# A change to a kernel

A Trainium2 kernel in Tile. Each change is traced through the code before it is run; then its result is given, and at the end why.

## The inputs

From the reference program:

~~~python
D_MODEL = 1024
BATCH = 1
SEQ = 512
DEPTH = 2
GRID_W = 64
CTX_LEN = 256
N_MIXERS = 2
NORM_EPS = 1e-6
DN_QK_HEADS = 8
DN_V_HEADS = 16
DN_HEAD_K = 128
DN_HEAD_V = 128
DN_KEY_DIM = DN_QK_HEADS * DN_HEAD_K
DN_VAL_DIM = DN_V_HEADS * DN_HEAD_V
DN_CONV_DIM = 2 * DN_KEY_DIM + DN_VAL_DIM
DN_CONV_K = 5
DN_CHUNK = 64
DN_IN_DIM = DN_CONV_DIM + DN_VAL_DIM + 4 * DN_V_HEADS
DT_MIN = 0.001
DT_MAX = 0.1
ATT_Q_HEADS = 8
ATT_KV_HEADS = 2
ATT_HEAD_DIM = 128
ATT_Q_DIM = ATT_Q_HEADS * ATT_HEAD_DIM
ATT_KV_DIM = ATT_KV_HEADS * ATT_HEAD_DIM
ATT_IN_DIM = ATT_Q_DIM + 2 * ATT_KV_DIM + ATT_Q_DIM
ATT_BLOCK = 128
ROPE_THETA = 10000.0
N_DN_LAYERS = (DEPTH + N_MIXERS - 1) // N_MIXERS
N_ATT_LAYERS = DEPTH // N_MIXERS
kernel_name = 'hybrid_deltanet_gqa_dit'
F32 = jnp.float32
_drawn_inputs = setup_inputs
def setup_inputs(seed: int = 0) -> dict:
    key = jax.random.key(seed)
    ks = jax.random.split(key, 20)
    nrm = lambda k, shape, scale: jax.random.normal(k, shape, F32) * scale
    d = D_MODEL
    n_dn, n_att = N_DN_LAYERS, N_ATT_LAYERS
    a_log = jnp.log(jax.random.uniform(ks[8], (n_dn, 2, DN_V_HEADS), F32, 1.0, 16.0))
    dt = jnp.exp(jax.random.uniform(ks[9], (n_dn, 2, DN_V_HEADS), F32, math.log(DT_MIN), math.log(DT_MAX)))
    dt_bias = dt + jnp.log(-jnp.expm1(-dt))
    return {
        'x': nrm(ks[0], (BATCH, SEQ, d), 1.0),
        'c': nrm(ks[1], (BATCH, d), 1.0),
        'ctx': nrm(ks[2], (BATCH, CTX_LEN, d), 1.0),
        'c_ctx': nrm(ks[3], (d,), 1.0),
        'norm_g': 1.0 + nrm(ks[4], (DEPTH, d), 0.02),
        'ada_w': nrm(ks[5], (DEPTH, d, 3 * d), 0.5 * d ** -0.5),
        'ada_b': nrm(ks[6], (DEPTH, 3 * d), 0.02),
        'dn_w_in': nrm(ks[7], (n_dn, d, DN_IN_DIM), d ** -0.5),
        'dn_conv_w': nrm(ks[10], (n_dn, DN_CONV_K, DN_CONV_DIM), DN_CONV_K ** -0.5),
        'dn_a_log': a_log,
        'dn_dt_bias': dt_bias,
        'dn_o_norm_g': 1.0 + nrm(ks[11], (n_dn, DN_HEAD_V), 0.02),
        'dn_w_out': nrm(ks[12], (n_dn, DN_VAL_DIM, d), DN_VAL_DIM ** -0.5),
        'att_w_in': nrm(ks[13], (n_att, d, ATT_IN_DIM), d ** -0.5),
        'att_q_norm_g': 1.0 + nrm(ks[14], (n_att, ATT_HEAD_DIM), 0.02),
        'att_k_norm_g': 1.0 + nrm(ks[15], (n_att, ATT_HEAD_DIM), 0.02),
        'att_w_out': nrm(ks[16], (n_att, ATT_Q_DIM, d), ATT_Q_DIM ** -0.5),
        'final_norm_g': 1.0 + nrm(ks[17], (d,), 0.02),
    }
def setup_inputs(seed=0):
    import zlib
    import numpy as np
    out = dict(_drawn_inputs(seed))
    spreads = {}
    factors = {'ctx': 2.784,
     'c_ctx': 2.693,
     'norm_g': 8.0,
     'ada_b': 3.435,
     'dn_o_norm_g': 8.0,
     'att_q_norm_g': 8.0,
     'att_k_norm_g': 8.0,
     'final_norm_g': 2.874}
    for name, (base, spread) in spreads.items():
        noise = np.random.default_rng([zlib.crc32(name.encode()), seed]).standard_normal(out[name].shape)
        drawn = base * np.exp(spread * noise) if base else spread * noise
        out[name] = __import__('jax').numpy.asarray(drawn.astype(out[name].dtype))
    for name, factor in factors.items():
        out[name] = (out[name] * factor).astype(out[name].dtype)
    return out
~~~

## The kernel

This version passes the check below. Parts that the changes do not touch are left out, as marked.

~~~python
from contextlib import ExitStack
import numpy as np
import concourse.bass as bass
import concourse.tile as tile
from concourse import mybir
F32 = mybir.dt.float32
F32R = mybir.dt.float32r
I32 = mybir.dt.int32
AF = mybir.ActivationFunctionType
ALU = mybir.AluOpType
AX = mybir.AxisListType
PSUM = bass.MemoryType.PSUM
DRAM = bass.MemoryType.DRAM
P = 128
# ... lines 15 to 19 left out
QH, VH = 8, 16
EPS = 1e-6
LOFF = NCTX
def host_constants():
# ... lines 24 to 26 left out
    same = (p[:, None] // 64) == (p[None, :] // 64)
# ... lines 28 to 31 left out
    first = (p < 64)[:, None]
    masks[:, 1] = np.where(first, pl <= f, pl >= f)
    masks[:, 2] = np.where(first, pl >= f, pl <= f)
# ... lines 35 to 69 left out
def backbone(tc, a, out):
    nc = tc.nc
    V, S, G, T = nc.vector, nc.scalar, nc.gpsimd, nc.tensor
# ... lines 73 to 190 left out
    on = ctile([P, 1], "ones")
    ones = on
    gcM = ap_.tile([P, 2, NT, VH], F32, tag="gcM", name="gcM", bufs=1)
    two = ap_.tile([P, 64], F32, tag="two", name="two", bufs=1)
# ... lines 195 to 198 left out
    square = st.tile([P, P], F32, tag="on", name="on")
# ... lines 200 to 214 left out
        S.activation(th0, cc, AF.Tanh, scale=0.5)
# ... lines 216 to 232 left out
    def x_copied(t, kh, E):
        (S.copy if E is S else V.tensor_copy)(xn[:, t, kh * 512:kh * 512 + 512], raw_x.pop((t, kh)).rearrange("p j c -> p (j c)"))
# ... lines 235 to 265 left out
    def ada_rows(q):
        ps, arows[q] = arows[q], st.tile([P, 512], F32, tag="rows", name=f"rows{q}", bufs=2)
        S.copy(arows[q], ps)
# ... lines 269 to 272 left out
    def ada_finished(i, ks, pc):
        pcv = pc.rearrange("p (v k j) -> p j v k", v=2, j=2)
        bb = chv[:, i * 24:i * 24 + 16].rearrange("p (v k) -> p v k", v=2)[:, :, ks]
        V.tensor_tensor(au[i][:, :, :, ks], pcv, bcast(bb, 1, 2), ALU.add)
        V.scalar_tensor_tensor(au[i][:, :, 1, ks], au[i][:, :, 1, ks], 1.0, bcast(chv[:, 48 + 8 * i:56 + 8 * i][:, ks], 1, 2), ALU.add, ALU.mult)
# ... lines 278 to 345 left out
    def late_rows(i, nb):
# ... lines 347 to 349 left out
        S.copy(room["rows"][:, nb // 2 % 2], ps)
# ... lines 351 to 362 left out
    def late_turned(half):
        pc = rr["pc"] = pa.tile([P, 512], F32, tag="gq", name=f"pc1{half}")
# ... lines 365 to 367 left out
    def late_applied(half):
        ada_finished(1, slice(half * 4, half * 4 + 4), rr["pc"][:, 0:16])
# ... lines 370 to 391 left out
    def k_high(h):
# ... lines 393 to 396 left out
        S.copy(khl[h][0][:, :, :m], kw[h][:, :, :m])
# ... lines 398 to 400 left out
    def k_products(h, i, ks):
        wh, wl = khl[h]
        c0, n = SPAN[i]
        if ks[0] == 0:
# ... lines 405 to 407 left out
        for k in ks:
# ... lines 409 to 446 left out
    def k_copied(h):
        kt, pt = room["late"].tile([P, NT, P], F32, tag="tok", name=f"kt{h}", bufs=4), ktr.pop(h)
        ktok[h] = kt
        for i, t0, n in halves():
            S.copy(kt[:, t0:t0 + n], pt[i][:, :n])
# ... lines 452 to 463 left out
    def k_kept(h):
        kb = kb_[h] = room["late"].tile([P, NT, P], F32, tag="kb", name=f"kb{h}", bufs=2)
        for i, t0, n in halves():
            pb = kpb[h][i]
            if h % 2:
                S.copy(raw(kb, t0 * P + 64, [[P, n], [-64, 2], [1, 64]]), raw(pb, 0, [[P, n], [64, 2], [1, 64]]))
            else:
                S.copy(kb[:, t0:t0 + n], pb[:, :n])
# ... lines 472 to 477 left out
    def ab_copied(i):
# ... lines 479 to 482 left out
        S.copy(gt_["abc"][:, c0:c0 + n], kbank.pop(("ab", i))[:, :n])
# ... lines 484 to 487 left out
    def ab_kept():
        S.copy(gt("ab", [P, 4, NT, VH]).rearrange("p c t h -> p t c h"), gt_["p"].rearrange("p t (c h) -> p t c h", c=4))
# ... lines 490 to 527 left out
    def gate_copied():
        S.copy(gt("gc").rearrange("p d t h -> p (d t h)"), gt_["pg"][:, 0:192])
# ... lines 530 to 558 left out
    def lines_kept():
        pr = gt_["pr"]
        S.copy(gt("rowsT", [96, 2, P]), pr[:96, 2 * P:].rearrange("p (q t) -> p q t", q=2))
        rowsG = gt("rowsG", [96, 4, 2, 64])
        prg = pr[:96, 0:2 * P].rearrange("p (q t) -> p q t", q=4)
        S.copy(rowsG[:, :, 0], prg)
        for c in (0, 32):
            S.copy(rowsG[:, :, 1, c:c + 32], prg[:, :, 32 - c:64 - c])
# ... lines 567 to 596 left out
    def decay(t, v, first, last, rows):
        df = dfs[t, v]
        for h in range(first, last):
# ... lines 600 to 608 left out
        S.activation(df, df, AF.Exp, scale=-1.0)
# ... lines 610 to 625 left out
    def m_masks_s(t):
        for gq, ps in enumerate(grams.pop(t)):
            S.copy(Gxs[t][:, gq * 4:gq * 4 + 4, 32:64], ps[:, :, 32:64])
# ... lines 629 to 679 left out
        S.activation(pn, pp, AF.Copy, scale=-1.0)
    def j_copies(t, b):
        c0, r = (b % 2) * 32, slice(b * 32, b * 32 + 32)
        for d in range(2):
            S.copy(room["Tt", t // 5][r, of(b, d), :, c0:c0 + 32], Us[t][r, d, lane(b, d)])
# ... lines 685 to 693 left out
    def j_end(t):
        pw = pws[t]
        for b in range(4):
            c0 = 32 - (b % 2) * 32
            S.copy(room["Tt", t // 5][b * 32:b * 32 + 32, of(b, b % 2), :, c0:c0 + 32], pw[b * 32:b * 32 + 32])
# ... lines 699 to 724 left out
    raw_w, split_w_, banks, accs_, sils, sums, turns = ({} for _ in range(7))
# ... lines 726 to 729 left out
    def w_high(n):
        c, h = heads[n]
        split_w_[n] = [ap_.tile([P, KT, P], F32R, tag=x, name=f"{x}_{c}{h}", bufs=3) for x in ("wh", "wl")]
        S.copy(split_w_[n][0], raw_w[n])
# ... lines 734 to 736 left out
    def gemm_part(n, i, half=None):
# ... lines 738 to 740 left out
        if half != 1:
# ... lines 742 to 744 left out
        for k in range(KT) if half is None else range(half * 4, half * 4 + 4):
# ... lines 746 to 784 left out
        sums[n] = ap_.tile([P, NT, P], F32, tag="tok", name=f"sq_q{heads[n][1]}", bufs=2).rearrange("p t k -> p (t k)")
# ... lines 786 to 795 left out
    def sums_copied(n):
        S.copy(rq[:, :, heads[n][1]], turns.pop(n)[:, 0:NT])
    def head_copied(n):
# ... lines 799 to 801 left out
        for i, t0, m in halves():
            S.copy(vt[:, t0:t0 + m, :], pt[i][:, :m, :])
# ... lines 804 to 860 left out
    def ready_at(x):
        at = x.since
        if any(y.end is None for y in x.behind):
# ... lines 864 to 868 left out
        for b in set(x.takes):
# ... lines 870 to 941 left out
        at = 0.5 + 0.1 * n
# ... lines 943 to 975 left out
        at = 18.0 + 6 * q
# ... lines 977 to 1002 left out
    for k in range(KT):
        for h in steps:
            wh, wl = halves_of[h]
            for i in range(2):
                first = not k
                x = Piece("PE", ((0.7, 0.36), (0.47, 0.24))[h == "ab"][i], 20 + 3 * k + (h == 0) + 0.5 * i, k_products, h, i, (k,), after=[wh, wl, ups[k, i]] + [x for j, x in steps[h] if j == i][-1:], takes=["g"] if first else (),
                          holds=[("wh", wh)] + ([] if first else [("g", owner[h, i])]), lands=0.2, slack=SOON)
                if first:
# ... lines 1011 to 1084 left out
    pr_ = K("PE", 0.9, -60, gate_lines, after=[v_, bd], takes=["tr"], lands=0.1)
    lk = K("ACT", 1.35, g + 20, lines_kept, after=[pr_], holds=[("tr", pr_)], lands=0.1)
# ... lines 1087 to 1089 left out
    rows_of, through = None, []
    for n, (i, nb) in enumerate(((0, 4), (0, 5), (1, 0), (1, 2), (1, 1), (1, 3), (1, 4), (1, 5))):
# ... lines 1092 to 1094 left out
        first, through = nb >= 4 or nb < 2, []
        ra = K("ACT", 0.62, e + 3, late_rows, i, nb, after=pr + ([] if first else [rows_of]), takes=["lrows"] if first else (), holds=[("gq", pr[0])] + ([] if first else [("lrows", rows_of)]), lands=0.1)
        rows_of = ra if first else rows_of
# ... lines 1098 to 1104 left out
        elif not first:
# ... lines 1106 to 1183 left out
    for pair in range(3):
        first = None
# ... lines 1186 to 1221 left out
    at = T0 + N * SLOT - 60
# ... lines 1223 to 1250 left out
    def scale_steps(gi, runs=None):
        runs = runs or RUNS[gi]
# ... lines 1253 to 1270 left out
        return list(times(oss, None, or2)) + steps + list(times(fo, 128.0 ** -0.5, rq))
    fw_c = tc.tile_pool(name="fw", bufs=2, side="left", reuse_waits="tile")
    fw = fw_c.__enter__()
    psC_c = tc.tile_pool(name="psC", bufs=2, space=PSUM, reuse_waits="tile")
    pcx = psC_c.__enter__()
    for tag, n in (("ks", 2), ("pr", 1), ("pq", 1)):
        for j in range(n):
            pcx.tile([P, 2, 2, P] if n == 2 else [P, 2, 4, P], F32, tag=tag, name=f"{tag}_{j}", bufs=n)
    psU_c = tc.tile_pool(name="psU", bufs=1, space=PSUM, reuse_waits="tile")
    pux = psU_c.__enter__()
    if True:
        ch.tile([P, 4, P], F32, tag="r0", name="r_0", bufs=1)
        St = [ch.tile([P, 2, 2, P], F32, tag=f"S{hh}", name=f"S{hh}", bufs=1) for hh in range(QH)]
        for tag, shape, n in (("vn", [P, 4, P], 2), ("vd", [P, 4, P], 2), ("T", [P, VH, 64], 1), ("v", [P, VH, P], 1), ("QK", [P, VH, 64], 1),
                              ("kt", [P, QH, P], 1), ("kq0", [P, QH, P], 1), ("kq1", [P, QH, P], 2), ("o", [P, 4, P], 2), ("r1", [P, 4, P], 1)):
            for i in range(n):
                ch.tile(shape, F32, tag=tag, name=f"{tag}_first{i}", bufs=n)
        def where(s):
            n, sl, base = (4, s, 0) if s < 4 else (8, s - 4, 2)
            visit = 0 if sl < n // 2 else 1
            return base + (sl if visit == 0 else n - 1 - sl), visit
        loads = {}
        mark = [None]
        def load_step(s):
            nm = f"_{s}"
            t, visit = where(s)
            if s == 0:
                (Tt, QK, kt), v = opening["m"], opening["v"]
                loads[s] = (None, kt, v, Tt, QK)
                return
            if s % 2:
                Tt = ch.tile([P, VH, 64], F32, tag="T", name="cT" + nm, bufs=1)
                v = ch.tile([P, VH, P], F32, tag="v", name="cv" + nm, bufs=1)
                QK = ch.tile([P, VH, 64], F32, tag="QK", name="cQK" + nm, bufs=1)
                kt = ch.tile([P, QH, P], F32, tag="kt", name="ckt" + nm, bufs=1)
            k0 = ch.tile([P, QH, P], F32, tag="kq0", name="ck" + nm, bufs=1) if s % 2 else by_key_heads(even_tile(s, "k"))
            if not s % 2:
                Tt, QK = even_tile(s, "T"), even_tile(s, "QK")
                kt, v = by_key_heads(even_tile(s, "kt")), values_tile(s)
            kq = [k0, ch.tile([P, QH, P], F32, tag="kq1", name="cq" + nm)]
            for w, src in enumerate((k_d, q_d)):
                dma(kq[w], src[t])
            values_loaded(t, v)
            mark[0] = matrices_loaded(t, visit, Tt, QK, kt)
            loads[s] = (kq, kt, v, Tt, QK)
        live = {}
        prq = [pcx.tile([P, 2, 4, P], F32, tag=tag, name=f"{tag}_all", bufs=1) for tag in ("pr", "pq")]
        def products(x):
            s, p = divmod(x, 4)
            if p == 0:
                load_step(s)
            t, visit = where(s)
            kq, kt, v, Tt, QK = loads[s]
            if s == 0:
                live[x] = [v[:, 4 * p:4 * p + 4]]
                return
            r = ch.tile([P, 4, P], F32, tag=f"r{x % 2}", name=f"r{x}", bufs=1)
            o = O[t][:, 4 * p:4 * p + 4] if visit == 0 else ch.tile([P, 4, P], F32, tag="o", name=f"o{x}", bufs=2)
            for j in range(2):
                hh = 2 * p + j
                ks = pcx.tile([P, 2, 2, P], F32, tag="ks", name=f"ks{x}_{j}", bufs=2)
                for w in range(2):
                    for d in range(2):
                        r0 = (visit ^ d) * 64
                        T.matmul(ks[r0:r0 + 64, w], kq[w][:, hh, r0:r0 + 64], St[hh][:, d], start=True, stop=True)
                for i in range(2):
                    h = 2 * hh + i
                    V.scalar_tensor_tensor(r[:, 2 * j + i], ks[:, 0, i], negV[:, visit, t, h:h + 1], v[:, h], ALU.mult, ALU.add)
                for i in range(2):
                    h = 2 * hh + i
                    S.activation(o[:, 2 * j + i], ks[:, 1, i], AF.Copy, scale=egV[:, visit, t, h:h + 1])
                if s < 11:
                    g_ = glb[:, visit, :, t, 2 * hh:2 * hh + 2]
                    G.tensor_tensor(St[hh], St[hh], bcast(g_, 3, P), ALU.mult)
            if visit == 1:
                oh = O[t][:, 4 * p:4 * p + 4]
                G.tensor_tensor(oh, oh, o, ALU.add)
            live[x] = [r]
        def solve(x):
            s, p = divmod(x, 4)
# ... lines 1351 to 1357 stand in the diff
                        r0, o0 = hf * 64, (hf ^ j) * 64
                        T.matmul(pr_[o0:o0 + 64, j, i], Tt[r0:r0 + 64, 4 * p + 2 * j + i, :], r[r0:r0 + 64, 2 * j + i], start=True, stop=True)
            vn = ch.tile([P, 4, P], F32, tag="vn", name=f"vn{x}", bufs=2)
            (V.tensor_copy if x == 0 else S.copy)(vn.rearrange("p (j i) d -> p j i d", j=2), pr_)
            vd = None
            if s < 11:
                vd = ch.tile([P, 4, P], F32, tag="vd", name=f"vd{x}", bufs=2)
                for c in range(4):
                    h = 4 * p + c
                    el = (elX if c > 1 else elV)[:, visit, t, h:h + 1]
                    if s == 0 and p > 1:
                        if c % 2 == 0:
                            G.tensor_tensor(vd[:, c:c + 2], vn[:, c:c + 2], bcast((elX if c > 1 else elV)[:, visit, t, h:h + 2], 2, P), ALU.mult)
                    elif s == 0:
                        V.tensor_scalar(vd[:, c], vn[:, c], el, None, ALU.mult)
                    else:
                        S.activation(vd[:, c], vn[:, c], AF.Copy, scale=el)
            live[x] = [vn, vd]
        def update(x):
            s, p = divmod(x, 4)
            t, visit = where(s)
            kq, kt, v, Tt, QK = loads[s]
            vn, vd = live.pop(x)
            po = prq[x % 2][:, :, 2:4]
            for i in range(2):
                for j in range(2):
                    for hf in range(2):
                        r0, i0 = hf * 64, (hf ^ j) * 64
                        T.matmul(po[r0:r0 + 64, j, i], QK[i0:i0 + 64, 4 * p + 2 * j + i, :], vn[i0:i0 + 64, 2 * j + i], start=True, stop=True)
            if s < 11:
                su = pux.tile([P, 2, 2, 2, P], F32, tag="su", name=f"su{x}", bufs=1)
                for j in range(2):
                    hh = 2 * p + j
                    for c0 in (0, 64):
                        for d in range(2):
                            r0 = (visit ^ d ^ j) * 64
                            T.matmul(su[c0:c0 + 64, d ^ j, j], kt[r0:r0 + 64, hh, c0:c0 + 64], vd[r0:r0 + 64, 2 * j:2 * j + 2], start=True, stop=True)
            oh = O[t][:, 4 * p:4 * p + 4]
            ov = oh.rearrange("p (j i) d -> p j i d", j=2)
            if s == 0:
                S.copy(ov, po)
            else:
                V.tensor_tensor(ov, po, ov, ALU.add)
            if s < 11:
                for j in range(2):
# ... lines 1403 to 1409 stand in the diff
    SCALE = 128.0 ** -0.5
    GROUPS = (((0, 0, 192), (1, 64, 64), (5, 256, 64)), ((4, 128, 64), (3, 64, 192), (2, 0, 320)))
    ZCOLS = (((0, 256), (NCTX + 192, 128)), ((NCTX, 192), (NCTX + 320, 192)))
    units0 = [(gi, h) for gi in range(2) for h in range(VH)]
    raws, zs_, halves, scaled, turned, ready, wo_at = {}, {}, {}, {}, {}, {}, {}
    turning = {}
    def trt(nm):
        return turning["p"].tile([P, 2, 2, P], F32, tag="pt", name=nm).rearrange("p a b d -> p (a b) d")
    def out_load(n):
        gi, h = units0[n]
        w = fw.tile([P, D], F32, tag="w", name=f"wo{h}_{gi}")
        wo_at[n] = dma(w, a["dn_w_out"][0, h * P:(h + 1) * P, :]).ins
        raws[n] = w
    def gate_load(n):
        gi, h = units0[n]
        z = fw.tile([P, 3 * P], F32, tag="z", name=f"z{h}_{gi}")
        c = 0
        for c0, m in ZCOLS[gi]:
            dma(z[:, c:c + m], z_d[h, :, c0:c0 + m])
            c += m
        zs_[n] = z
    def out_high(n):
        gi, h = units0[n]
        wh = fw.tile([P, D], F32R, tag="wh", name=f"woh{h}_{gi}", bufs=3)
        S.copy(wh, raws[n])
        halves[n] = [wh]
    def out_low(n):
        gi, h = units0[n]
        wl = fw.tile([P, D], F32R, tag="wl", name=f"wol{h}_{gi}", bufs=3)
        G.tensor_tensor(wl, raws.pop(n), halves[n][0], ALU.subtract)
        halves[n].append(wl)
    ALL = (0, 1, 2)
    def out_scale(n, js=ALL):
        gi, h = units0[n]
        if js[0] == 0:
            scaled[n] = fw.tile([P, 3, P], F32, tag="so", name=f"so{h}_{gi}", bufs=2)
        for j in js:
            t = GROUPS[gi][j][0]
            S.activation(scaled[n][:, j], O[t][:, h], AF.Copy, scale=fo[:, SLOT[t], h:h + 1])
    def out_turn(n, js=ALL):
        if js[0] == 0:
            turned[n] = trt(f"pt{n}")
        for j in js:
            T.transpose(turned[n][:, j, :], scaled[n][:, j], ident)
    def out_gated(n, js=ALL):
        gi, h = units0[n]
        pt, z = turned[n], zs_[n]
        for j in js:
            t, off, st_ = GROUPS[gi][j]
            pj = pt[:, j].rearrange("p (a k) -> p a k", a=2)
            V.scalar_tensor_tensor(pj, pj, og, raw(z, off, [[st_, 2], [1, 64]]), ALU.mult, ALU.mult)
    def out_cast(n, js=ALL):
        gi, h = units0[n]
        if js[0] == 0:
            ready[n] = [fw.tile([P, 3, P], F32R, tag=f"y{i}", name=f"y{i}_{h}_{gi}") for i in range(2)]
        S.copy(ready[n][0][:, js[0]:js[-1] + 1], turned[n][:, js[0]:js[-1] + 1])
    def out_rest(n, js=ALL):
        a0, b0 = js[0], js[-1] + 1
        y = ready[n]
        V.tensor_tensor(y[1][:, a0:b0], turned[n][:, a0:b0], y[0][:, a0:b0], ALU.subtract)
    accs = {}
    def acc_of(gi, j):
        if (gi, j) not in accs:
            tag = ("ks", "pr", "pq")[j] if gi == 0 else ("pr", "ks", "pq")[j]
            if tag == "ks":
                accs[gi, j] = [pcx.tile([P, 2, 2, P], F32, tag="ks", name=f"po{gi}{j}{nh}", bufs=2).rearrange("p a b d -> p (a b d)") for nh in range(2)]
            else:
                t_ = pcx.tile([P, 2, 4, P], F32, tag=tag, name=f"po{gi}{j}", bufs=1).rearrange("p n a d -> p n (a d)")
                accs[gi, j] = [t_[:, nh] for nh in range(2)]
        return accs[gi, j]
    def out_product(n, j):
        gi, h = units0[n]
        y, ww = ready[n], halves[n]
        acc = acc_of(gi, j)
        for nh in range(2):
            for x, (i, k) in enumerate(PASS):
                T.matmul(acc[nh], y[i][:, j, :], ww[k][:, nh * 512:(nh + 1) * 512], start=h == 0 and x == 0, stop=h == VH - 1 and x == 2)
    ctx_chain, chain = scale_steps(0, ((0, 0, 2),)), scale_steps(0, ((2, 5, 1),))
    written0 = tc.manual_schedule(engines={T.engine, V.engine, S.engine, G.engine})
    written0.__enter__()
# ... lines 1490 to 1615 left out
        S.activation(pv, pv, AF.Identity, bias=b_, scale=s_)
# ... lines 1617 to 1625 left out
    for n in range(32):
# ... lines 1627 to 1668 left out
        if n in (18, 20, 23, 25):
            k0 = {18: 0, 20: 2, 23: 4, 25: 6}[n]
            wv = wkvs.pop(k0)
            S.copy(wkv[0][:, k0:k0 + 2], wv)
# ... lines 1673 to 1753 left out
    def kv_norm(tiles, nm, where=None):
# ... lines 1755 to 1760 left out
    def kv_values(tiles):
        for t in tiles:
            S.copy(vv[0][:, t], pkv[t][:, 256:512])
# ... lines 1764 to 1767 left out
    def transposed(x, dst, h0, c0, ps):
# ... lines 1769 to 1771 left out
        S.copy(hi, ps[:, :2])
# ... lines 1773 to 1816 left out
            h_columns(4, 8, lat[2 * k:2 * k + 2], r_l)
        kv_block(k, (2, 3, 4, 5))
        if k == 0:
            kv_values((0, 1))
        if k == 2:
            kv_norm((0, 1), "c", (pkv[0][:, 256:260], pkv[0][:, 272:276]))
        if k in (3, 4):
            kr[k - 3] = k_rotated(k - 3)
        if k in (4, 5):
            k_turned(k - 4, kr.pop(k - 4))
    kv_c.__exit__(None, None, None)
    hpool_c.__exit__(None, None, None)
    yp = es.enter_context(tc.tile_pool(name="yp", bufs=1, side="right", reuse_waits="tile"))
    yT = [yp.tile([P, 8, NLAT], F32R, tag=f"yT{i}", name=f"yT{i}", bufs=1) for i in range(2)]
    at_c = tc.tile_pool(name="at", bufs=2, side="right", reuse_waits="tile")
    at = at_c.__enter__()
    aq_c = tc.tile_pool(name="aq", bufs=2, side="right", reuse_waits="tile")
    aq = aq_c.__enter__()
    pg = [pP.tile([P, 512], F32, tag=f"kv{i}", name=f"pg{i}") for i in range(2)]
    qTs, zts, pTs, prs = {}, {}, {}, {}
    def q_ready(p):
        qTs["w", p] = load_q(p)
        qTs[p] = [aq.tile([P, 2, NLAT], F32R, tag=f"qT{i}", name=f"qT{p}_{i}") for i in range(2)]
        qTs["s", p] = aq.tile([P, 4, 2], F32, tag="sq", name=f"sq{p}")
    def q_bank(p, t):
        return pg[1 if p == 0 and t == 3 else 1 - t % 2][:, 0:256]
    def q_products(p, t, ks):
        if t == 0 and ks[0] == 0:
            q_ready(p)
        wq = qTs["w", p]
        for k in ks:
            for n_, (i, j) in enumerate(PASS):
                T.matmul(q_bank(p, t), uL[i][:, k, t * P:(t + 1) * P], wq[j][:, k], start=k == 0 and n_ == 0, stop=k == KT - 1 and n_ == 2)
    def q_squares(p, t):
        for h in range(2):
            jk = tmp.tile([P, P], F32, tag="jk", name=f"qj{p}{t}{h}")
            S.activation(jk, q_bank(p, t)[:, h * P:(h + 1) * P], AF.Square, accum_out=qTs["s", p][:, t, h:h + 1])
    def q_cosines(p, t):
        x = q_bank(p, t).rearrange("p (h d) -> p h d", h=2)
        o = tmp.tile([P, 2, P], F32, tag="qr", name=f"qr{p}{t}", bufs=2)
        V.tensor_tensor(o, x, bcast(cg[0][:, t], 1, 2), ALU.mult)
        return o
    def q_sines(p, t, o):
        x = q_bank(p, t).rearrange("p (h d) -> p h d", h=2)
        V.tensor_tensor(x, x, bcast(sg[0][:, t], 1, 2), ALU.mult)
        o4 = o.rearrange("p h (s d) -> p h s d", s=2)
        V.tensor_tensor(o4, o4, raw(x, 64, [[128, 2], [-64, 2], [1, 64]]), ALU.add)
    def q_turned(p, t, o):
        transposed(o, qTs[p], 0, t * P, tr_tile(f"qt{p}{t}"))
    def q_norm_steps(p, room_, t0, t1):
        n = 2 * (t1 - t0)
        s_ = qTs["s", p].rearrange("p t h -> p (t h)")[:, 2 * t0:2 * t1]
        x, t = (room_[:, i * 16:i * 16 + n] for i in range(2))
        y = rsp.tile([P, 8], F32, tag="qy", name=f"qy{p}{t0}")[:, 0:n]
        steps = [
            lambda: V.tensor_scalar(x, s_, 1.0 / P, EPS, ALU.mult, ALU.add),
            lambda: V.tensor_scalar(y.bitcast(I32), x.bitcast(I32), -0.5, float(0x5F3759DF), ALU.mult, ALU.add),
        ]
        for i in range(3):
            to = s_ if i == 2 else y
            steps += [
                lambda: V.scalar_tensor_tensor(t, x, -0.5, y, ALU.mult, ALU.mult),
                lambda: V.tensor_tensor(t, t, y, ALU.mult),
                lambda to=to: V.scalar_tensor_tensor(to, t, 1.5, y, ALU.add, ALU.mult),
            ]
        return steps
    def z_bank(hq):
        return pg[hq % 2 if hq > 1 else 0]
    def z_products(hq, ks):
        if ks[0] == 0:
            zts["w", hq] = zw if hq == 0 else load_z(hq)
        wz = zts["w", hq]
        for k in ks:
            for n_, (i, j) in enumerate(PASS):
                T.matmul(z_bank(hq), wz[j][:, k], uL[i][:, k], start=k == 0 and n_ == 0, stop=k == KT - 1 and n_ == 2)
    def z_tanh(hq):
        zts[hq] = at.tile([P, NLAT], F32, tag="zt", name=f"zt{hq}", bufs=4)
        S.activation(zts[hq], z_bank(hq), AF.Tanh, scale=0.5)
    def z_rest(hq):
        V.scalar_tensor_tensor(zts[hq], zts[hq], 1.0, z_bank(hq), ALU.add, ALU.mult)
    def z_gate(hq):
        z_tanh(hq)
        z_rest(hq)
    begun = set()
    def scores(u, first=False):
        hq, t = divmod(u, 4)
        g, b = hq // 4, u % 2
        own, shared = (slice(0, 512), slice(512, 768)) if b == 0 else (slice(256, 768), slice(0, 256))
        for c in (own,) if first else (shared,) if u in begun else (own, shared):
            for n_, (i, j) in enumerate(PASS):
                q = qTs[hq // 2][i][:, hq % 2, t * P:(t + 1) * P]
                T.matmul(s3[:, b, c], q, kT[j][:, g, c], start=n_ == 0, stop=n_ == 2)
    def maxima(u):
        hq, t = divmod(u, 4)
        b = u % 2
        top = (pg[0] if u in (24, 25) else spare)[:, b:b + 1]
        V.tensor_reduce(top, s3[:, b], AX.X, ALU.max, negate=True)
        nm_ = at.tile([P, 1], F32, tag="nm", name=f"nm{u}")
        V.tensor_tensor(nm_, top, qTs["s", hq // 2][:, t, hq % 2:hq % 2 + 1], ALU.mult)
        return nm_
    def powers(u, nm_):
        hq, t = divmod(u, 4)
        pr = at.tile([P, NTOK], F32, tag="pr", name=f"pr{u}", bufs=3)
        sm = at.tile([P, 1], F32, tag="sm", name=f"sm{u}")
        S.activation(pr, s3[:, u % 2], AF.Exp, bias=nm_, scale=qTs["s", hq // 2][:, t, hq % 2:hq % 2 + 1], accum_out=sm)
        V.reciprocal(sm, sm)
        prs[u] = pr, sm
    def shares(u):
        pr, sm = prs[u]
        S.activation(pr, pr, AF.Copy, scale=sm)
    def turn(u, ps):
        pr, _ = prs.pop(u)
        for i3 in range(2):
            for j in range(3):
                T.transpose(ps[i3][:, j, :], pr[:, (i3 * 3 + j) * P:(i3 * 3 + j + 1) * P], ident)
    def turned(u, ps):
        t = u % 4
        if t % 2 == 0:
            pTs[u // 2] = [at.tile([P, NT, 256], F32R, tag=f"pT{i}", name=f"pT{u // 2}_{i}") for i in range(2)]
        for i3 in range(2):
            S.copy(pTs[u // 2][0][:, i3 * 3:i3 * 3 + 3, (t % 2) * P:(t % 2 + 1) * P], ps[i3][:, :3])
    def turned_lo(u, ps):
        t = u % 4
        for i3 in range(2):
            hi, lo = (x[:, i3 * 3:i3 * 3 + 3, (t % 2) * P:(t % 2 + 1) * P] for x in pTs[u // 2])
            V.tensor_tensor(lo, ps[i3][:, :3], hi, ALU.subtract)
    def values(u2, kts):
        g = u2 // 8
        pT = pTs[u2]
        for kt_ in kts:
            for n_, (i, j) in enumerate(PASS):
                T.matmul(po[:, 0:256], vv[i][:, kt_, g * P:(g + 1) * P], pT[j][:, kt_], start=kt_ == 0 and n_ == 0, stop=kt_ == NT - 1 and n_ == 2)
    def gated(u2):
        hq, c0 = u2 // 2, (u2 % 2) * 256
        pTs.pop(u2)
        y32 = po[:, 0:256]
        V.scalar_tensor_tensor(y32, y32, 0.5, zts[hq][:, c0:c0 + 256], ALU.mult, ALU.mult)
        ys = [y[:, hq, c0:c0 + 256] for y in yT]
        S.copy(ys[0], y32)
        V.tensor_tensor(ys[1], y32, ys[0], ALU.subtract)
    def out_block(k, t, acc, nhs=(0, 1)):
        for nh in nhs:
            for n_, (i, j) in enumerate(PASS):
                T.matmul(acc[nh], yT[i][:, k, t * P:(t + 1) * P], wo[j][:, k, nh * 512:(nh + 1) * 512], start=k == 0 and n_ == 0, stop=k == KT - 1 and n_ == 2)
    every = range(KT)
    z_products(0, every)
    q_products(0, 0, every)
    kv_norm(lat, "l")
    z_gate(0)
    kr[2] = k_rotated(2)
    q_squares(0, 0)
    qo = q_cosines(0, 0)
    q_sines(0, 0, qo)
    q_products(0, 1, every)
    k_turned(2, kr.pop(2))
    q_turned(0, 0, qo)
    kr[3] = k_rotated(3)
    q_squares(0, 1)
    qo = q_cosines(0, 1)
    q_sines(0, 1, qo)
    q_products(0, 2, every)
    k_turned(3, kr.pop(3))
    kr[4] = k_rotated(4)
    q_squares(0, 2)
    norms = q_norm_steps(0, pkv[2][:, 0:32], 0, 3)
    some(norms, 5)
    q2 = q_cosines(0, 2)
    q_sines(0, 2, q2)
    z_products(1, range(4))
    q_turned(0, 1, qo)
    k_turned(4, kr.pop(4))
    kr[5] = k_rotated(5)
    some(norms, 99)
    z_products(1, range(4, 8))
    q_turned(0, 2, q2)
    kv_values(lat)
    q_products(0, 3, range(4))
    k_turned(5, kr.pop(5))
    q_products(0, 3, range(4, 8))
    z_gate(1)
    psG_c.__exit__(None, None, None)
    psA_c = tc.tile_pool(name="psS", bufs=1, space=PSUM, reuse_waits="tile")
    pS = psA_c.__enter__()
    s3 = pS.tile([P, 2, NTOK], F32, tag="s3", name="s3")
    po = pS.tile([P, 512], F32, tag="po", name="po1")
    spare = po[:, 256:512]
    hs = []
    def load_hs(t):
        hs.append(wp.tile([P, D], F32, tag="w", name=f"hs{t}", bufs=3))
        dma(hs[t], h_d[t])
    pieces1 = []
    for p in range(1, 4):
        pieces1 += [(z_products, 2 * p), (z_products, 2 * p)] + [(q_products, p, t) for t in range(4)]
        pieces1 += [(z_products, 2 * p + 1)] * 2
    for u in range(32 + 4):
        piece = pieces1[u] if u < len(pieces1) else None
        last = (q_products, 0, 3) if u == 0 else pieces1[u - 1] if u <= len(pieces1) else None
        turning = 2 <= u < 34
        if u < 32:
            scores(u)
        if u >= 6 and u % 2 == 0:
            gated((u - 6) // 2)
        ps = [tr_tile(f"pt{u}_{i3}") for i3 in range(2)]
        o = None
        if last and last[0] is q_products:
            q_squares(*last[1:])
            o = q_cosines(*last[1:])
        elif last and u % 2 == 0:
            z_tanh(last[1])
        if u == 0:
            norms = q_norm_steps(0, spare[:, 16:48], 3, 4)
        if turning:
            turn(u - 2, ps)
            turned(u - 2, ps)
        nm_ = maxima(u) if u < 32 else None
        if o is not None:
            q_sines(*last[1:], o)
        if turning:
            turned_lo(u - 2, ps)
        if last and last[0] is z_products and u % 2 == 0:
            z_rest(last[1])
        if u < 32:
            powers(u, nm_)
        if u % 8 == 6 and u < 24:
            norms = q_norm_steps(u // 8 + 1, pg[0][:, 256:288], 0, 4)
        if u % 8 in (6, 7) or u == 1:
            some(norms, 7 if u % 8 == 6 else 99)
        for half in range(2):
            if piece and piece[0] is q_products:
                q_products(*piece[1:], range(half * 4, half * 4 + 4))
            elif piece:
                k0 = 4 * (u % 2) + 2 * half
                z_products(piece[1], range(k0, k0 + 2))
            elif half == 0 and 26 <= u < 33:
                out_block(u - 26, 0, pg)
            elif half == 0 and u >= 33:
                s_all = raw(s3, 0, [[1, 3 * 512]])
                acc1 = [s_all[:, nh * 512:(nh + 1) * 512] for nh in range(2)]
                for k in ((0, 1, 2), (3, 4, 5), ())[u - 33]:
                    out_block(k, 1, acc1)
                if u == 35:
                    out_block(7, 0, pg)
            if half == 1 and o is not None:
                q_turned(*last[1:], o)
            if u == 32 and half == 0:
                aq_c.__exit__(None, None, None)
                f2_c = tc.tile_pool(name="fo", bufs=2, side="right", reuse_waits="tile")
                f2 = f2_c.__enter__()
                fg = f2.tile([P, D], F32, tag="fg", name="fg", bufs=1)
                gate1 = f2.tile([P, 1, D], F32, tag="gate1", name="gate1", bufs=1)
                ss = f2.tile([P, 4, 3], F32, tag="ss", name="ss", bufs=1)
                dma(gate1, gate_d[1])
                for t in range(3):
                    load_hs(t)
                dma(fg, a["final_norm_g"].unsqueeze(0).partition_broadcast(P).squeeze(1))
                G.tensor_scalar(fg, fg, -(2.0 ** 0.5), None, ALU.mult)
            if half == 0 and u in (24, 25):
                scores(u + 1, first=True)
                begun.add(u + 1)
            if half == 1 and u >= 4:
                u2, h_ = divmod(u - 4, 2)
                values(u2, range(3 * h_, 3 * h_ + 3))
        if u < 32:
            shares(u)
        if u == 23:
            gemm_c.__exit__(None, None, None)
            wo_c = tc.tile_pool(name="wo", bufs=2, side="left", reuse_waits="tile")
            wp = wo_c.__enter__()
            wo = [wp.tile([P, KT, D], F32R, tag=f"wo{i}", name=f"wo{i}", bufs=1) for i in range(2)]
            for k in range(KT):
                w = wp.tile([P, D], F32, tag="w", name=f"wf{k}", bufs=3)
                dma(w, a["att_w_out"][0, k * P:(k + 1) * P, :])
                G.tensor_copy(wo[0][:, k], w)
                G.tensor_tensor(wo[1][:, k], w, wo[0][:, k], ALU.subtract)
    gated(15)
    acc = [pg, acc1, [tr_tile(f"pso2{nh}").rearrange("p a b -> p (a b)") for nh in range(2)], [s_all[:, 1024:1536], po, pg[0]]]
    jks = [f2.tile([P, D], F32, tag="jko", name=f"jko{t}") for t in range(2)]
    CHUNKS = [((0, 512), (512, 512))] * 3 + [((0, 512), (512, 256), (768, 256))]
    def place(t, c0):
        return (2, 0) if t == 3 and c0 == 768 else divmod(c0, 512)
    def out_chunk(k, t, c0, n):
        cc_, (bank, b0) = slice(c0, c0 + n), place(t, c0)
        for x, (i, j) in enumerate(PASS):
            T.matmul(acc[t][bank][:, b0:b0 + n], yT[i][:, k, t * P:(t + 1) * P], wo[j][:, k, cc_], start=k == 0 and x == 0, stop=k == KT - 1 and x == 2)
    def finish_part(t, i):
        c0, n = CHUNKS[t][i]
        c, (bank, b0) = slice(c0, c0 + n), place(t, c0)
        jk = jks[t]
        V.tensor_tensor(jk[:, c], acc[t][bank][:, b0:b0 + n], gate1[:, 0, c], ALU.mult)
        V.tensor_tensor(hs[t][:, c], hs[t][:, c], jk[:, c], ALU.add)
        S.activation(jk[:, c], hs[t][:, c], AF.Square, accum_out=ss[:, t, i:i + 1])
    def finish_sum(t, i):
        if i == 0:
            V.tensor_scalar(ss[:, t, 0:1], ss[:, t, 0:1], 1.0 / D, EPS, ALU.mult, ALU.add)
        else:
            V.tensor_scalar(ss[:, t, 0:1], ss[:, t, i:i + 1], 1.0 / D, ss[:, t, 0:1], ALU.mult, ALU.add)
    def finish_norm(t):
        x = ss[:, t, 0:1]
        y, w = (f2.tile([P, 1], F32, tag=f"fr{i}", name=f"fr{i}_{t}") for i in range(2))
        V.tensor_scalar(y.bitcast(I32), x.bitcast(I32), -0.5, float(0x5F3759DF - 0x400000), ALU.mult, ALU.add)
        for _ in range(3):
            V.tensor_scalar(w, x, y, y, ALU.mult, ALU.mult)
            V.tensor_scalar(y, w, 1.5, y, ALU.subtract, ALU.mult)
        return y
    def send(t, x, c, q):
        if t == 3:
            q(out[0, 192:320, c], x[:, c])
            return
        for hf in range(2):
            c_ = t if hf == 0 else 7 - t
            q(out[0, c_ * 64:c_ * 64 + 64, c], x[hf * 64:hf * 64 + 64, c])
    def finish_row(t):
        finish_sum(t, 1)
        r = finish_norm(t)
        return r
    def finish_sent(t, r):
        V.scalar_tensor_tensor(jks[t], hs[t], r, fg, ALU.mult, ALU.mult)
        send(t, jks[t], slice(0, D), dma)
    for k in (6, 7):
        out_block(k, 1, acc[1])
    def out_tile(t):
        for c0, n in CHUNKS[t]:
            for k in range(KT):
                out_chunk(k, t, c0, n)
    out_tile(2)
    finish_part(0, 0)
    finish_part(0, 1)
    finish_sum(0, 0)
    finish_part(1, 0)
    r = finish_row(0)
    finish_part(1, 1)
    out_tile(3)
    finish_sent(0, r)
    load_hs(3)
    finish_sum(1, 0)
    r = finish_row(1)
    finish_sent(1, r)
    jks.append(at.tile([P, NT, 256], F32, tag="pT0", name="jko2").rearrange("p t c -> p (t c)")[:, 0:D])
    jks.append(f2.tile([P, D], F32, tag="jko", name="jko3"))
    hg = wp.tile([P, D], F32, tag="w", name="hg", bufs=3)
    def weighed(i):
        c0, n = CHUNKS[3][i]
# ... lines 2159 to 2215 left out
~~~

## The check

Each version is built for the chip and then run in the instruction-level simulator with its race detector on. The run must end, and the outputs must be finite and agree with the reference within bounds. A version can fail by a data race, a semaphore race, a deadlock, NaN or inf, wrong values, a read of memory that it has not written, or a refusal by the build. The simulator fills memory that was never written with NaN and refuses most reads of bytes that still belong to an earlier tile. Tile gives a tile its slot at its first write; tiles of one tag take their slots in the order in which the code first writes them, while other ready work may be reordered; a deadlock over slots is found when the kernel is built. The race detector takes semaphore waits and drains, with what follows from them, as order. Queue order serves between TensorE's matmuls and transposes, except in the row-tile case below; on another engine it does not order a compute instruction's write after an earlier compute instruction's read, whatever the distance. It also counts as data races, when nothing orders them, two engines on one PSUM bank and 32-partition quadrant, reads included; two matmuls from different row tiles of one tiling mode into one bank and quadrant; and two Pool instructions in which different Q7 cores both read or both write the same 16 partitions, the cores being counted from each operand's start partition. A wait on an engine's compute instruction covers its earlier compute instructions. Most reads of SBUF or PSUM bytes last written under another tensor's name are refused, padding included.

## Change 1, to the kernel above

~~~diff
--- before.py
+++ after.py
@@ -1351,7 +1351,7 @@
             t, visit = where(s)
             Tt = loads[s][3]
             r, = live[x]
-            pr_ = prq[x % 2][:, :, 0:2]
+            pr_ = prq[x % 2][:, :, 0:2] if x < 47 else pcx.tile([P, 2, 2, P], F32, tag="ks", name="pr47", bufs=2)
             for i in range(2):
                 for j in range(2):
                     for hf in range(2):
@@ -1403,7 +1403,7 @@
                     hh = 2 * p + j
                     sj = raw(su[:, 0, 0] if j == 0 else su[:, 1, 1], 0, [[512 - 1024 * j, 2], [P, 2], [1, P]])
                     if s == 0:
-                        V.tensor_copy(St[hh], sj)
+                        (S.copy if j else V.tensor_copy)(St[hh], sj)
                     else:
                         V.tensor_tensor(St[hh], sj, St[hh], ALU.add)
     PASS = ((0, 0), (0, 1), (1, 0))
~~~

### Trace

1. Hunk 1, in `solve`: for x = 47 only, `pr_` stops being a view of `prq[1]` (tag "pq", [P,2,4,P] F32, 4096 B, two banks) and becomes a tile of tag "ks", [P,2,2,P] F32, 2048 B, one bank, in pool psC. Hunk 2, in `update`: for s == 0 and j = 1, the first write of `St[hh]` from `su` (tag "su", two banks) moves from VectorE to ScalarE.

2. Hunk 2, operands. `su` is [P,2,2,2,P], 1024 fp32 per partition, so index 0 selects the bank. For j = 0, `sj` starts at element 0 and steps +512. For j = 1 it starts at `su[:, 1, 1]`, element 768, and steps -512 to 256. Both stay inside the tile. ScalarE may read PSUM and write SBUF in fp32, and the shapes [P,2,2,P] agree with `St[hh]`.

3. Hunk 2, does ScalarE now collide with VectorE on `su`? Each j reads both banks and all quadrants, so `V.tensor_copy(St[2p])` and `S.copy(St[2p+1])` touch the same banks. Unordered, that would be a conflict, reads included. Both are accesses to one tensor `su`, though, and Tile serializes same-bank pairs of two engines within a tensor. The copies are therefore semaphore-ordered, at some cost in time.

4. Hunk 2, later readers. `St[hh]` is next read by `T.matmul(ks[...], kq..., St[hh][:, d])` in `products` at s = 1, then scaled by `G.tensor_tensor`. Those dependencies follow the tile history, whichever engine wrote. The release of `su0` before `su1` depends on all its accessors, ScalarE included. Nothing is left open by this hunk.

5. Hunk 1, shape and slot. x = 47 is s = 11, p = 3. `vn.rearrange("p (j i) d -> p j i d", j=2)` is [P,2,2,P], the same as `pr_`, so `S.copy` is legal. All 512 columns on both partition halves get written: (j, i) covers four 128-column blocks, and o0 takes 0 and 64 for each. Every matmul has `start=True, stop=True`; clearing bits harms nothing because none accumulates. The "ks" slots hold ks47_0 and ks47_1 beforehand, and these are released by the `r` and `o` work of `products(47)`. Where `acc_of(0, 0)` takes its own "ks" pair relative to this tile lies in lines left out, so the slot order cannot be completed here.

6. Hunk 1, which row tile writes where? The matmul is `T.matmul(pr_[o0:o0 + 64, j, i], Tt[r0:r0 + 64, ...], r[r0:r0 + 64, ...])` with `r0, o0 = hf * 64, (hf ^ j) * 64`. K is 64 and the output has 64 partitions, so all are of one 64x64 tiling mode, with row tile r0.
For i = 0 the trips are:
j=0, hf=0: rows 0-63 to partitions 0-63.
j=0, hf=1: rows 64-127 to partitions 64-127.
j=1, hf=0: rows 0-63 to partitions 64-127.
j=1, hf=1: rows 64-127 to partitions 0-63.
The i = 1 trips repeat this pattern one 128-column block further.

7. With x = 45 as a comparison, `prq[1][:, :, 0:2]` has stride 512 fp32 on j, so j selects the bank. Bank j=0 takes partitions 0-63 only from row tile 0 and 64-127 only from row tile 64. Bank j=1 takes the opposite pairing. No bank and quadrant sees two row tiles within the solve.

8. With x = 47, the stride of j is 2·128 = 256 fp32, 1024 B. Both j values fall in the single 2 KiB bank. Partitions 64-127 receive trip 2 from row tile 64, then trip 3 from row tile 0, in the same bank and quadrants. Trip 4 does the same to partitions 0-63 after trip 1. The columns are disjoint (j=0 at 0, j=1 at 256), but the PSUM page of the Trainium skill says that two TensorE writes from different row tiles of one tiling mode into one bank and quadrant raise the collision, and it guards by bank and quadrant, not address.

9. Could something order trips 2 and 3? No instruction of another engine stands between them, and both wait on the same inputs `Tt` and `r`. Tile gives two TensorE instructions queue order only, and queue order does not serve across row tiles. The race therefore exists on every schedule that keeps these eight matmuls.

10. The `po` half for x = 47 remains in `prq[1][:, :, 2:4]`, with j still selecting the bank, so the update itself is unaffected.

11. Weighing: hunk 2 is ordered by the tracker and harmless. Hunk 1 folds two banks into one, so opposite row tiles meet in one bank and quadrant at x = 47. That is certain; a slot cycle with the accumulators is only possible, from unprinted lines. The forecast is a data race reported among the matmuls of `solve(47)`.

Verdict before the run: it fails with a data race (chance of passing: 4 in 100).

### Result

The version failed with a data race.

~~~text
PsumBankConflict: PSUM bank conflict (core 0): PE WRITE(pr47_9777) and the earlier PE WRITE(pr47_9777) both use PSUM bank 0, partitions 64-95, and nothing orders them: the earlier instruction is PE instruction #5341 and engine PE is only synchronized with PE instructions through #5323. PSUM collision: two Tensor Engine matmuls from different row tiles (stationary operands at SBUF partitions 64 and 0, tiling mode 64x64) write the same PSUM bank quadrant (partitions 64-127 and 64-127) without ordering. The PE array runs different row tiles of one tiling mode concurrently; on trn2 this is NRT error 1004 (PSUM_COLLISION) at 4 or more fp32 columns per matmul and silently wrong sums at 1-2 columns.
Prior Instruction I-9779 :  PE Matmult out=[dt.float32@pr47_9777_set+32768:[[512, 64], [1, 128]]] in=[dt.float32@r47_9732_set+32768:[[512, 64], [1, 128]], dt.float32@cT_11_9534_set+66304:[[1024, 64], [1, 64]]] start_tensor_calc=True stop_tensor_calc=True tile_size=(64, 64) tile_position=(64, 64) 
Current Instruction I-9780 :  PE Matmult wait:S[DVE_49]>=974 out=[dt.float32@pr47_9777_set+33024:[[512, 64], [1, 128]]] in=[dt.float32@r47_9732_set+256:[[512, 64], [1, 128]], dt.float32@cT_11_9534_set+896:[[1024, 64], [1, 64]]] start_tensor_calc=True stop_tensor_calc=True tile_size=(64, 64) tile_position=(0, 64) 
~~~

## Trying a fix

Step 8 found this: prior I-9779, at tile_position (64, 64), and current I-9780, at (0, 64), both write pr47 in bank 0, partitions 64-95. The pr47 allocation set it off. A repair must give each j its own bank.

~~~diff
--- before.py
+++ after.py
@@ -1352,12 +1352,19 @@
             Tt = loads[s][3]
             r, = live[x]
-            pr_ = prq[x % 2][:, :, 0:2] if x < 47 else pcx.tile([P, 2, 2, P], F32, tag="ks", name="pr47", bufs=2)
+            if x < 47:
+                prj = [prq[x % 2][:, j, 0:2] for j in range(2)]
+            else:
+                prj = [pcx.tile([P, 2, 2, P], F32, tag="ks", name=f"pr47_{j}", bufs=2)[:, 0] for j in range(2)]
             for i in range(2):
                 for j in range(2):
                     for hf in range(2):
                         r0, o0 = hf * 64, (hf ^ j) * 64
-                        T.matmul(pr_[o0:o0 + 64, j, i], Tt[r0:r0 + 64, 4 * p + 2 * j + i, :], r[r0:r0 + 64, 2 * j + i], start=True, stop=True)
+                        T.matmul(prj[j][o0:o0 + 64, i], Tt[r0:r0 + 64, 4 * p + 2 * j + i, :], r[r0:r0 + 64, 2 * j + i], start=True, stop=True)
             vn = ch.tile([P, 4, P], F32, tag="vn", name=f"vn{x}", bufs=2)
-            (V.tensor_copy if x == 0 else S.copy)(vn.rearrange("p (j i) d -> p j i d", j=2), pr_)
+            if x < 47:
+                (V.tensor_copy if x == 0 else S.copy)(vn.rearrange("p (j i) d -> p j i d", j=2), prq[x % 2][:, :, 0:2])
+            else:
+                for j in range(2):
+                    S.copy(vn[:, 2 * j:2 * j + 2], prj[j])
             vd = None
             if s < 11:
~~~

Each j of x = 47 now has its own one-bank "ks" tile, so every bank and quadrant meets one row tile, as in `prq`. Only the written half is read, and `vn` is still filled whole. Both "ks" slots are now taken after ks47_0 and ks47_1, whose readers are already issued. The new risk is a slot cycle with the "ks" accumulators, likely written later; the failing version built with one such tile, which makes that cycle unlikely. Chance of passing: 87 in 100.

The patched version passed the check.

The run confirms that two one-bank "ks" tiles end the row-tile race in the simulator; the patched version was not run on a chip. The patch cures the fault and keeps hunk 2 and the move of x = 47 to tag "ks", but holds both "ks" slots and splits one ScalarE copy in two. "A repair must give each j its own bank" is too strong: ordering the row tiles would also serve. The forecast's place for the accumulators guessed at left-out lines.

## Why change 1 failed

The deciding rule, in the message and on the PSUM page of the Trainium skill, is that different row tiles of one tiling mode need ordering within one bank and quadrant even where columns are disjoint. Before the change, the 512-element stride of j in `prq` kept them in separate banks. A chip would be harmed: the page measured error 1004 at 4 or more fp32 columns, and these have 128. The failing version was not run on a chip.

The trace in hindsight. Step 8 decided it, on the trip list of step 6. Step 9 is false in "both wait on the same inputs `Tt` and `r`": trip 2 reads `r[64:128, 0]` and `Tt` rows 64-127, trip 3 reads `r[0:64, 2]` and `Tt` rows 0-63, and trip 3 carries its own wait, `S[DVE_49]>=974`. That wait does not order it after trip 2, so the race stands. Step 5 left the slot order of "ks" open because of left-out lines; the failing version was built with one extra tile and the patched version passed with two, so no slot deadlock arose in either. Steps 2 to 4 hold in the simulator, since the patched version keeps `(S.copy if j else V.tensor_copy)`.

To carry over. When the PSUM destination of matmuls from different row tiles of one tiling mode moves to a tile of another shape, recompute which index selects the bank, and list the row tiles that write each bank and quadrant. Where two meet, give them separate banks or quadrants, or order them.
